# A change to a kernel

A Trainium2 kernel in raw Bass. Each change is traced through the code before it is run; then its result is given, and at the end why.

## The inputs

From the reference program:

~~~python
D_MODEL = 1024
BATCH = 1
SEQ = 256
DEPTH = 2
MEM_LEN = 256
EPS = 1e-6
CONV_A_WIDTH = D_MODEL // 2
CONV_A_KERNEL = 31
DIL_PATTERNS = ((128, 1), (512, 4), (2048, 16))
DIL_GROUPS = len(DIL_PATTERNS)
DIL_HEADS = 4
DIL_HEAD_DIM = 64
DIL_WIDTH = DIL_GROUPS * DIL_HEADS * DIL_HEAD_DIM
DIL_OUT = DIL_HEADS * DIL_HEAD_DIM
BLOCK = 128
SC_WIDTH = D_MODEL // 2
SC_KERNEL = 3
N_BRANCH = 3
OFF_A = 0
OFF_Q = OFF_A + 2 * CONV_A_WIDTH
OFF_K = OFF_Q + DIL_WIDTH
OFF_V = OFF_K + DIL_WIDTH
OFF_CB = OFF_V + DIL_WIDTH
OFF_CC = OFF_CB + SC_WIDTH
OFF_CH = OFF_CC + SC_WIDTH
OFF_G = OFF_CH + SC_WIDTH
N_IN = OFF_G + N_BRANCH * D_MODEL
XATTN_HEADS = 4
XATTN_HEAD_DIM = D_MODEL // XATTN_HEADS
D_FF = ((8 * D_MODEL // 3 + 255) // 256) * 256
N_EXPERTS = 8
TOP_K = 2
MOE_FF = 7 * D_MODEL // 2
N_DENSE = (DEPTH + 1) // 2
N_MOE = DEPTH // 2
kernel_name = "hybrid_conv_dilated_shortconv_moe_block"
_drawn_inputs = setup_inputs
def setup_inputs(seed: int = 0) -> dict:
    key = jax.random.key(seed)
    ks = iter(jax.random.split(key, 40))
    def nrm(shape, scale):
        return jax.random.normal(next(ks), shape, jnp.float32) * scale
    def gain(shape):
        return 1.0 + nrm(shape, 0.02)
    L = DEPTH
    return {
        "x": nrm((BATCH, SEQ, D_MODEL), 1.0),
        "mem": nrm((BATCH, MEM_LEN, D_MODEL), 1.0),
        "norm_mix_g": gain((L, D_MODEL)),
        "w_in": nrm((L, D_MODEL, N_IN), D_MODEL ** -0.5),
        "b_in": nrm((L, N_IN), 0.02),
        "a_conv_w": nrm((L, CONV_A_KERNEL, CONV_A_WIDTH), CONV_A_KERNEL ** -0.5),
        "a_conv_b": nrm((L, CONV_A_WIDTH), 0.02),
        "a_ln_g": gain((L, CONV_A_WIDTH)),
        "a_ln_b": nrm((L, CONV_A_WIDTH), 0.02),
        "a_w_out": nrm((L, CONV_A_WIDTH, D_MODEL), CONV_A_WIDTH ** -0.5),
        "b_w_out": nrm((L, DIL_OUT, D_MODEL), DIL_OUT ** -0.5),
        "c_conv_w": nrm((L, SC_KERNEL, SC_WIDTH), SC_KERNEL ** -0.5),
        "c_w_out": nrm((L, SC_WIDTH, D_MODEL), SC_WIDTH ** -0.5),
        "w_o": nrm((L, D_MODEL, D_MODEL), D_MODEL ** -0.5),
        "norm_x_g": gain((L, D_MODEL)),
        "norm_mem_g": gain((L, D_MODEL)),
        "xq_w": nrm((L, D_MODEL, D_MODEL), D_MODEL ** -0.5),
        "xk_w": nrm((L, D_MODEL, D_MODEL), D_MODEL ** -0.5),
        "xv_w": nrm((L, D_MODEL, D_MODEL), D_MODEL ** -0.5),
        "xo_w": nrm((L, D_MODEL, D_MODEL), D_MODEL ** -0.5),
        "norm_ffn_g": gain((L, D_MODEL)),
        "ffn_w1": nrm((N_DENSE, D_MODEL, D_FF), D_MODEL ** -0.5),
        "ffn_w3": nrm((N_DENSE, D_MODEL, D_FF), D_MODEL ** -0.5),
        "ffn_w2": nrm((N_DENSE, D_FF, D_MODEL), D_FF ** -0.5),
        "moe_router": nrm((N_MOE, D_MODEL, N_EXPERTS), D_MODEL ** -0.5),
        "moe_w1": nrm((N_MOE, N_EXPERTS, D_MODEL, MOE_FF), D_MODEL ** -0.5),
        "moe_w3": nrm((N_MOE, N_EXPERTS, D_MODEL, MOE_FF), D_MODEL ** -0.5),
        "moe_w2": nrm((N_MOE, N_EXPERTS, MOE_FF, D_MODEL), MOE_FF ** -0.5),
        "final_g": gain((D_MODEL,)),
    }
def setup_inputs(seed=0):
    import zlib
    import numpy as np
    out = dict(_drawn_inputs(seed))
    spreads = {}
    factors = {'a_ln_b': 2.807,
     'norm_x_g': 5.042,
     'norm_mem_g': 4.225,
     'final_g': 7.495,
     'norm_ffn_g': 3.41}
    for name, (base, spread) in spreads.items():
        noise = np.random.default_rng([zlib.crc32(name.encode()), seed]).standard_normal(out[name].shape)
        drawn = base * np.exp(spread * noise) if base else spread * noise
        out[name] = __import__('jax').numpy.asarray(drawn.astype(out[name].dtype))
    for name, factor in factors.items():
        out[name] = (out[name] * factor).astype(out[name].dtype)
    return out
~~~

## The kernel

This version passes the check below. Parts that the changes do not touch are left out, as marked.

~~~python
import concourse.bass as bass
from concourse import mybir
from contextlib import ExitStack
F32 = mybir.dt.float32
F32R = mybir.dt.float32r
BF16 = mybir.dt.bfloat16
U32 = mybir.dt.uint32
I32 = mybir.dt.int32
ALU = mybir.AluOpType
ACT = mybir.ActivationFunctionType
AX = mybir.AxisListType
P = 128
D = 1024
S = 256
DB = D // P
# ... lines 16 to 19 left out
AB = AW // P
KA, KC = 31, 3
GROUPS, HEADS, DH = 3, 4, 64
XH = 4
FF = 2816
FFB = FF // 256
NE, EFF = 8, 3584
FSTEPS = EFF // 512
SLOTS = 128
RAW, SPLIT = 6, 3
CW = 2048
NEG = -1e30
PLAN = [("agate", 0), ("aval", 0), ("agate", 1), ("aval", 1)]
# ... lines 33 to 38 left out
AT = {what: c for c, what in enumerate(PLAN)}
IN_BLOCK = {"aval": 0, "agate": 2, "q": 4, "k": 7, "v": 10, "cb": 13, "cc": 15, "ch": 17, "ga": 19, "gb": 23, "gc": 27}
C_FFN = len(PLAN)
# ... lines 42 to 48 left out
BASE = [0, 57 + 3 * FFB]
WT_BANK, XT_BANK, FINAL_BANK = (0, 1, 4, 5), (4, 5, 6, 1), (2, 3, 7, 0)
MOE = BASE[1] + 57
# ... lines 52 to 58 stand in the diff
    with ExitStack() as ctx:
        def sb(name, shape, dt=F32):
            return ctx.enter_context(nc.sbuf_tensor(name, shape, dt))
        def sem(name):
            return ctx.enter_context(nc.semaphore(name))
        raw = sb("raw", [P, RAW, CW])
        whi = sb("whi", [P, SPLIT, CW], F32R)
        wlo = sb("wlo", [P, SPLIT, CW], F32R)
        h_hl = sb("h_hl", [P, 2, DB, S], F32R)
        act_hl = sb("act_hl", [P, 4096], F32R)
        xT = sb("xT", [P, DB, S])
        memhat = sb("memhat", [P, DB, S])
        U = sb("U", [P, 14720])
        par = sb("par", [P, 4, P])
# ... lines 73 to 75 left out
        rstd = sb("rstd", [P, S])
        router = sb("router", [P, DB, NE])
        small = sb("small", [P, 36])
        bank = [ctx.enter_context(nc.psum_tensor(f"bank{i}", [P, 512], F32)) for i in range(8)]
# ... lines 80 to 89 left out
        def v(at, *shape):
            size = 1
            for s_ in shape:
                size *= s_
            ap = act_hl[:, at:at + size]
            return ap.rearrange("p (a b) -> p a b", a=shape[0]) if len(shape) == 2 else ap
        sq, hf = u(0, DB, S), u(2048, DB, S)
        qT, kT = u(0, 6, S), u(1536, 6, S)
        vtok = u(3072, TB, GROUPS * HEADS * DH)
        apad = u(4608, AB, KA - 1 + S)
        aacc, agate = u(5752, AB, S), u(5752, AB, S)
# ... lines 101 to 111 left out
        m_early = u(0, DB, S).bitcast(F32R)
        o_hi, o_lo = v(2048, 2, S), v(2560, 2, S)
        kx, qx = u(4096, DB, S), u(6144, DB, S)
        vx = u(8192, TB, D)
# ... lines 116 to 123 stand in the diff
        sel = u(6144, TB, NE, SLOTS)
        wsel = u(8448, TB, NE, SLOTS)
# ... lines 126 to 162 left out
        w_raw = [sem(f"w_raw{i}") for i in range(RAW)]
# ... lines 164 to 166 left out
        w_used = sem("w_used")
        in_par, in_x, in_mem, in_vb, in_rt = (sem(s_) for s_ in ("in_par", "in_x", "in_mem", "in_vb", "in_rt"))
# ... lines 169 to 172 left out
        x_ready = sem("x_ready")
# ... lines 174 to 177 left out
        ss_done = sem("ss_done")
        rt_ready = sem("rt_ready")
# ... lines 180 to 185 stand in the diff
        gated = sem("gated")
        pads = sem("pads")
# ... lines 188 to 190 left out
        ln_xc, ln_sq, ln_rt, ln_y = (sem(s_) for s_ in ("ln_xc", "ln_sq", "ln_rt", "ln_y"))
        a_f, a_hi_s, a_lo_s = sem("a_f"), sem("a_hi_s"), sem("a_lo_s")
        sc_done, mx_ready, pr_ready, pt_done, pT_ready, pv_done, o_ready = (
            sem(s_) for s_ in ("sc_done", "mx_ready", "pr_ready", "pt_done", "pT_ready", "pv_done", "o_ready"))
        oT_done, o_hi_s, o_lo_s = sem("oT_done"), sem("o_hi_s"), sem("o_lo_s")
        mg_hi_s, mg_lo_s = sem("mg_hi_s"), sem("mg_lo_s")
        xs_done, xm_ready, xp_ready, xn_ready, xpt_done, xpT_ready, xpv_done, xo_hi_s, xo_lo_s = (
            sem(s_) for s_ in ("xs_done", "xm_ready", "xp_ready", "xn_ready", "xpt_done", "xpT_ready",
                               "xpv_done", "xo_hi_s", "xo_lo_s"))
        z_ready = sem("z_ready")
        silu_s, g_s, g_hi_s, g_lo_s = sem("silu_s"), sem("g_s"), sem("g_hi_s"), sem("g_lo_s")
# ... lines 202 to 216 left out
        fo_done, fo_sq, fo_ms, fo_rt, fo_ready, out_sent = (
            sem(s_) for s_ in ("fo_done", "fo_sq", "fo_ms", "fo_rt", "fo_ready", "out_sent"))
# ... lines 219 to 221 left out
        def local(n):
            lay = int(n >= BASE[1])
            return lay, n - BASE[lay]
        def kind(n):
            return PLAN[local(n)[1]][0]
        def slot(n, r):
            return (n - EXTRAS * r) % RAW, (n - EXTRAS * r) // RAW + 1
        def landed(n):
            if EXTRA <= n < EXTRA + EXTRAS:
                return extra[n - EXTRA], w_extra[n - EXTRA], 16
            at, times = slot(n, int(n > EXTRA))
# ... lines 233 to 240 stand in the diff
                return x_ready, 12 * lay + (4 if kind(n) == "wo" else 8) + PLAN[c][1] + 1
            dense = [BASE[i] + k for i in range(LAYERS) for k in range(C_FFN) if PLAN[k][0] not in ("wo", "xo")]
            mine = by_vector(n)
            return (out_dve if mine else out_act), sum(1 for m in dense if m <= n and by_vector(m) == mine)
# ... lines 245 to 248 left out
        def _(sp):
            def load(at, src, wait=None, words=CW):
                if wait is not None:
                    sp.wait_ge(lo_ready, wait)
                sp.dma_start(raw[:, at, 0:words], src[:, 0:words]).then_inc(w_raw[at], 16)
# ... lines 254 to 333 left out
        def _(gp):
# ... lines 335 to 339 left out
            gp.affine_select(out=ident[:], in_=ident[:], compare_op=ALU.not_equal, fill=1.0, base=0,
                             pattern=[[-1, P]], channel_multiplier=1).then_inc(const, 1)
# ... lines 342 to 348 stand in the diff
                gp.memset(cpad[:, :, 0:KC - 1], 0.0).then_inc(pads, 1)
                if lay == 0:
# ... lines 351 to 357 stand in the diff
                        gp.tensor_tensor(sq[:, 2 * pair, :], sq[:, 2 * pair, :], sq[:, 2 * pair + 1, :], ALU.add)\
                          .then_inc(sq_sum, 1)
                        if pair:
                            gp.wait_ge(sq_sum, sums + 2 * pair)
                            gp.tensor_tensor(sq[:, 0, :], sq[:, 0, :], sq[:, 2 * pair, :], ALU.add).then_inc(sq_sum, 1)
# ... lines 363 to 402 left out
        def _(act):
            def split_at(src, arrived, value, n, used, words=CW):
                act.wait_ge(arrived, value)
                if used is not None:
                    act.wait_ge(w_used, used)
                act.activation(whi[:, n % SPLIT, 0:words], src[:, 0:words], ACT.Copy).then_inc(hi_ready, 1)
            def split(n):
                split_at(*landed(n), n, n - SPLIT + 1 if n >= SPLIT else None, used_words(n))
            def squares(q, pair):
                act.wait_ge(x_ready, 4 * q + pair + 1)
                if q and pair == 0:
                    act.wait_ge(ss_done, q)
                act.activation(sq[:, 2 * pair:2 * pair + 2, :], xT[:, 2 * pair:2 * pair + 2, :],
                               ACT.Square).then_inc(sq_ready, 1)
            def before_root():
                act.activation(small[:, 33:34], small[:, 32:33], ACT.Sqrt)
# ... lines 419 to 426 stand in the diff
            act.dma_start(prow[0:124, 0, :], b_in.rearrange("l (c p) -> (l c) p", p=P)).then_inc(in_par, 16)
# ... lines 428 to 430 left out
            for at, src in ((G_MIX, norm_mix_g), (G_X, norm_x_g), (G_MEM, norm_mem_g), (G_FFN, norm_ffn_g),
                            (A_CB, a_conv_b), (A_LG, a_ln_g), (A_LB, a_ln_b)):
                m = src.shape[0] * src.shape[1] // P
                act.dma_start(prow[at:at + m, 3, :], src.rearrange("l (c p) -> (l c) p", p=P)).then_inc(in_par, 16)
# ... lines 435 to 448 left out
            def bias(lay, cblock):
                return par[:, 0, 62 * lay + cblock:62 * lay + cblock + 1]
            def take(n, dst, func, lay, block_):
                src = bank[2 * (n % 2)]
                for i in range(2):
                    ins = act.activation(dst[i], src[:, 256 * i:256 * i + 256], func,
                                         bias=bias(lay, 2 * block_ + i))
# ... lines 456 to 464 left out
            def head_pT(lay, h):
# ... lines 466 to 468 left out
                act.activation(pT1[:, 2, :], bank[6][:, 0:256], ACT.Copy).then_inc(pT_ready, 1)
            def post(n):
                lay, c = local(n)
                b = BASE[lay]
                what, i = PLAN[c]
# ... lines 474 to 480 stand in the diff
                    take(n, [dst[:, 2 * i + k, :] for k in range(2)], ACT.Identity, lay, blk)
                elif what in ("q", "k"):
                    dst = qT if what == "q" else kT
                    take(n, [dst[:, 2 * i + k, :] for k in range(2)], ACT.Identity, lay, blk)
# ... lines 485 to 490 left out
                elif what in ("xk", "xq", "xv"):
                    src = bank[2 * (n % 2)][:].rearrange("p (a b) -> p a b", a=2)
                    dst = {"xk": kx[:, 2 * i:2 * i + 2, :], "xq": qx[:, 2 * i:2 * i + 2, :],
                           "xv": vx[:, :, 256 * i:256 * i + 256]}[what]
                    act.activation(dst, src, ACT.Copy).then_inc(out_act, 1)
# ... lines 496 to 501 stand in the diff
                    for k in range(4):
                        act.activation(memhat[:, 2 * k:2 * k + 2, :], bank[4 + k][:].rearrange("p (a b) -> p a b", a=2),
                                       ACT.Copy).then_inc(mT_ready, 1)
# ... lines 505 to 508 left out
                if n == 2:
                    act.wait_ge(mss_done, 1)
                    act.activation(rstd[:], bank[7][:, 0:256], ACT.Sqrt, bias=small[:, 32:33]).then_inc(mrt_ready, 1)
                if c == C_AT:
                    act.wait_ge(c_f, lay + 1)
                    act.activation(c_hi, cacc, ACT.Copy).then_inc(c_hi_s, 1)
# ... lines 515 to 540 left out
                if c == AT["xv", 2]:
                    for i in range(4):
                        act.wait_ge(xpt_done, 4 * lay + i + 1)
                        act.activation(pTx[:, 2 * i:2 * i + 2, :], bank[4 + i][:].rearrange("p (a b) -> p a b", a=2),
                                       ACT.Copy).then_inc(xpT_ready, 1)
                if c == AT["xv", 3]:
                    for i in range(4):
                        act.wait_ge(xpv_done, 4 * lay + i + 1)
                        act.activation(h_hl[:, 0, 2 * i:2 * i + 2, :], bank[4 + i][:].rearrange("p (a b) -> p a b", a=2),
# ... lines 550 to 560 stand in the diff
                if c == LN_AT[0]:
                    act.wait_ge(ln_xc, lay + 1)
                    act.activation(asq, aacc, ACT.Square).then_inc(ln_sq, 1)
                if c == LN_AT[1]:
                    act.wait_ge(ln_st, 2 * lay + 2)
                    act.activation(rstd[:], bank[LN_BANK[1]][:, 0:256], ACT.Sqrt, scale=float(D) / AW,
                                   bias=small[:, 32:33]).then_inc(ln_rt, 1)
                if c == LN_AT[1] + 1:
                    act.wait_ge(ln_y, lay + 1)
                    for k in range(AB):
                        ins = act.activation(asq[:, k, :], aacc[:, k, :], ACT.Silu,
                                             scale=par[:, 3, A_LG + 4 * lay + k:A_LG + 4 * lay + k + 1],
                                             bias=par[:, 3, A_LB + 4 * lay + k:A_LB + 4 * lay + k + 1])
                    ins.then_inc(a_f, 1)
                    act.wait_ge(a_f, lay + 1)
                    act.activation(a_hi, asq, ACT.Copy).then_inc(a_hi_s, 1)
                if c == MEM_AT[0]:
                    for half in range(2):
# ... lines 579 to 589 stand in the diff
                    post(n - SPLIT)
                    split(n)
                    after_split(n - SPLIT)
                if lay == 0:
                    f = b + C_FFN
                    for k in range(3):
# ... lines 596 to 620 stand in the diff
                        split(n + SPLIT)
# ... lines 622 to 634 left out
            def experts(r):
                first = MOE + NE * PER_E * r
# ... lines 637 to 709 left out
            for i in range(4):
# ... lines 711 to 713 left out
                if i % 2:
                    t = i // 2
                    act.wait_ge(fo_ms, t + 1)
                    act.activation(small[:, 6 + t:7 + t], small[:, 4 + t:5 + t], ACT.Sqrt, scale=1.0 / D,
                                   bias=small[:, 32:33]).then_inc(fo_rt, 1)
        @block.vector
        def _(dve):
            own = [0]
            def mine(ins):
                own[0] += 1
                ins.then_inc(dve_own, 1)
            def settled():
                dve.wait_ge(dve_own, own[0])
            def split_at(src, n, value, words=CW):
                dve.wait_ge(hi_ready, value)
                dve.tensor_tensor(wlo[:, n % SPLIT, 0:words], src[:, 0:words],
# ... lines 730 to 748 stand in the diff
                           .then_inc(h_lo_s, 1)
            dve.wait_ge(const, 5)
            mine(dve.tensor_scalar(ban[:, 0, :], dist, 0.0, NEG, ALU.is_lt, ALU.mult))
            mine(dve.tensor_scalar(ban[:, 1, :], dist, float(P), NEG, ALU.is_gt, ALU.mult))
            settled()
            mine(dve.tensor_tensor(mask[:, 0, :], ban[:, 0, :], ban[:, 1, :], ALU.add))
            for g, dilation in ((1, 4), (2, 16)):
# ... lines 756 to 760 left out
                settled()
            for i in range(4):
                dve.wait_ge(tr_done, 1 + i)
# ... lines 764 to 770 stand in the diff
                xb = xT[:, 2 * pair:2 * pair + 2, :]
                dve.tensor_tensor(xb, bank[2 * (n % 2)][:].rearrange("p (a b) -> p a b", a=2), xb, ALU.add)\
                   .then_inc(x_ready, 1)
            taps = [0, 0]
            def conv_a_ops(lay, count):
                for _ in range(count):
                    k, c = divmod(taps[0] - KA * AB * lay, AB)
                    w = par[:, 1 + lay, 4 * k + c:4 * k + c + 1]
                    src = apad[:, c, k:k + S]
# ... lines 780 to 822 left out
            def gate_out(n, k):
                what, i = PLAN[local(n)[1]]
                to = (merged if what == "cout" else gates)[:, 4 * i + 2 * k:4 * i + 2 * k + 2, :]
                return dve.tensor_tensor(to, bank[2 * (n % 2) + k][:].rearrange("p (a b) -> p a b", a=2), to, ALU.mult)
            def add_out(pair):
                to = merged[:, 2 * pair:2 * pair + 2, :]
                dve.tensor_tensor(to, gates[:, 2 * pair:2 * pair + 2, :], to, ALU.add).then_inc(gated, 1)
            def post(n):
                lay, c = local(n)
                b = BASE[lay]
# ... lines 833 to 849 stand in the diff
                    dve.tensor_tensor(vtok[:, :, 256 * i:256 * i + 256], src[:].rearrange("p (a b) -> p a b", a=2),
                                      vbias[:, 256 * i:256 * i + 256].unsqueeze(1).to_broadcast([P, TB, 256]), ALU.add)\
# ... lines 852 to 857 stand in the diff
                    s_, val = taken(b + AT[gate, 2 if alone else 2 * i + 1])
                    dve.wait_ge(s_, val)
                    if not alone:
                        mine(gate_out(n, 1))
                    gate_out(n, 0).then_inc(out_dve, 1)
                    if what != "cout":
                        s_, val = taken(n)
                        dve.wait_ge(s_, val)
# ... lines 866 to 869 left out
                elif (what, i) == ("ga", 3):
                    s_, val = taken(n)
# ... lines 872 to 918 left out
                if c == LN_AT[1] + 1:
# ... lines 920 to 922 left out
                    dve.tensor_tensor(aacc, aacc, rstd[:].unsqueeze(1).to_broadcast([P, AB, S]), ALU.mult).then_inc(ln_y, 1)
                if c == LN_AT[1] + 2:
                    dve.wait_ge(a_hi_s, lay + 1)
                    dve.tensor_tensor(a_lo, asq, a_hi.bitcast(F32), ALU.subtract).then_inc(a_lo_s, 1)
                if c in MEM_AT[1:]:
                    half = MEM_AT.index(c) - 1
                    dve.wait_ge(m_early_s, 2 * lay + half + 1)
                    dve.tensor_tensor(m_lo[:, 4 * half:4 * half + 4, :], hf[:, 4 * half:4 * half + 4, :],
                                      m_early[:, 4 * half:4 * half + 4, :].bitcast(F32), ALU.subtract).then_inc(m_lo_s, 1)
                if c == AT["ga", 3]:
                    for pair in range(4):
                        pr = slice(2 * pair, 2 * pair + 2)
                        dve.wait_ge(mg_hi_s, 4 * lay + pair + 1)
                        dve.tensor_tensor(h_hl[:, 1, pr, :], merged[:, pr, :], h_hl[:, 0, pr, :].bitcast(F32), ALU.subtract)\
# ... lines 937 to 943 stand in the diff
                        mine(dve.tensor_reduce(small[:, 24 + 2 * i:26 + 2 * i],
                                               bank[4 + i][:].rearrange("p (a b) -> p a b", a=2), AX.X, ALU.max))
                        settled()
                        dve.tensor_scalar(small[:, 8 + 2 * i:10 + 2 * i], small[:, 24 + 2 * i:26 + 2 * i], -1.0 / 16, None,
                                          ALU.mult).then_inc(xm_ready, 2)
# ... lines 949 to 956 left out
                if c == AT["xv", 3]:
                    for i in range(4):
                        dve.wait_ge(xo_hi_s, 4 * lay + i + 1)
                        dve.tensor_tensor(h_hl[:, 1, 2 * i:2 * i + 2, :], bank[4 + i][:].rearrange("p (a b) -> p a b", a=2),
# ... lines 961 to 1002 stand in the diff
                        post(n)
                        split(n + SPLIT)
# ... lines 1005 to 1143 left out
            for t in range(TB):
# ... lines 1145 to 1150 left out
                for i in range(2):
                    dve.scalar_tensor_tensor(yout[:, t, 512 * i:512 * i + 512], bank[FINAL_BANK[2 * t + i]][:],
                                             small[:, 6 + t:7 + t], gfin[:, 512 * i:512 * i + 512],
                                             op0=ALU.mult, op1=ALU.mult).then_inc(fo_ready, 1)
        @block.tensor
        def _(pe):
# ... lines 1157 to 1159 left out
                return pe.matmul(o, st[1], mv[0], start=False, stop=stop, **kw)
            def wt(n, k, cols, at, width):
# ... lines 1162 to 1174 stand in the diff
                    if o and midway:
                        midway()
                    for k in range(DB):
# ... lines 1178 to 1184 stand in the diff
                free(n)
                for t in range(TB):
                    for k in range(DB):
# ... lines 1188 to 1190 left out
                ins.then_inc(w_used, 1)
# ... lines 1192 to 1199 left out
            def chunk_out(n, hi, lo, kb, midway=None):
# ... lines 1201 to 1208 left out
                ins.then_inc(w_used, 1)
# ... lines 1210 to 1213 left out
            def norm_pair(q, pair):
                if q in SUMMED and pair < 3:
                    if pair == 2:
                        pe.wait_ge(sq_sum, 5 * SUMMED.index(q) + 5)
                        pe.matmul(norm_bank(q)[:, 0:256], ones[:], sq[:, 0, :], start=True, stop=False)
                    return
                pe.wait_ge(sq_ready, 4 * q + pair + 1)
                for k in (2 * pair, 2 * pair + 1):
# ... lines 1222 to 1227 stand in the diff
                        c, t = 2 * i + k // 2, k % 2
                        ins = pe.transpose(bank[banks[i]][:, P * k:P * k + P], src[:, t, P * c:P * c + P], ident[:])
# ... lines 1230 to 1233 left out
            pe.wait_ge(in_par, 11 * 16)
            for t in range(4):
# ... lines 1236 to 1243 stand in the diff
                    pe.wait_ge(s_, val)
                for g in range(GROUPS):
# ... lines 1246 to 1275 left out
            for lay in range(LAYERS):
                b = BASE[lay]
                for c, (what, i) in enumerate(PLAN):
# ... lines 1279 to 1298 left out
                                                   otok[:, t, P * i:P * i + P], ident[:])
                        ins.then_inc(oT_done, 1)
# ... lines 1301 to 1307 stand in the diff
                            s_, val = taken(b + cc)
                            pe.wait_ge(s_, val)
# ... lines 1310 to 1324 left out
                    if c == AT["xo", 0]:
                        s_, val = taken(b + AT["xv", 3])
# ... lines 1327 to 1353 left out
                    elif what == "aout":
                        pe.wait_ge(a_lo_s, lay + 1)
                        chunk_out(n, a_hi, a_lo, AB)
# ... lines 1357 to 1363 stand in the diff
                    elif (what, i) == ("wo", 0):
                        chunk_in(n, (mg_lo_s, 4 * lay))
                    elif (what, i) == ("xq", 0):
                        chunk_in(n, (h_lo_s, 12 * lay + 4))
                    elif (what, i) == ("xo", 0):
# ... lines 1369 to 1412 stand in the diff
                    ins = pe.transpose(bank[i][:, P * k:P * k + P], hf[:, c, P * (i // 2):P * (i // 2) + P], ident[:])
# ... lines 1414 to 1464 left out
                def up(c, e, o):
                    n0 = first + c
                    half = c % 2
                    pe.wait_ge(lo_ready, PER_E * e + n0 + 1)
                    for k in range(4):
                        tok = tuple(a[:, P * (4 * half + k):P * (4 * half + k) + P] for a in (he_hi, he_lo))
                        ins = three(o, tok, wt(n0, k, 512, 0, 512), half == 0 and k == 0, half == 1 and k == 3)
                    ins.then_inc(w_used, 1)
# ... lines 1473 to 1477 left out
                def down(c, e, f, half, k_e):
                    n0 = first + c
                    pe.wait_ge(lo_ready, PER_E * e + n0 + 1)
                    if half == 0:
                        pe.wait_ge(e_lo, k_e + f + 1)
                    for k in range(2):
                        at = P * (2 * half + k)
                        hid = (eT_hi[:, at:at + P], eT_lo[:, at:at + P])
                        for o in range(2):
                            ins = three(bank[4 + o][:], hid, wt(n0, k, D, 512 * o, 512), f == 0 and half == 0 and k == 0,
                                        f == FSTEPS - 1 and half == 1 and k == 1)
                    ins.then_inc(w_used, 1)
# ... lines 1490 to 1599 left out
    for lay in range(LAYERS):
# ... lines 1601 to 1603 left out
        for c, (what, i) in enumerate(PLAN):
# ... lines 1605 to 1654 left out
~~~

## The check

Each version is built for the chip and then run in the instruction-level simulator with its race detector on. The run must end, and the outputs must be finite and agree with the reference within bounds. A version can fail by a data race, a semaphore race, a deadlock, NaN or inf, wrong values, a read of memory that it has not written, or a refusal by the build. The simulator fills memory that was never written with NaN and refuses most reads of bytes that still belong to an earlier tile.

## Change 1, to the kernel above

~~~diff
--- before.py
+++ after.py
@@ -52,7 +52,8 @@
 PER_E = 6 * FSTEPS
 EXTRAS = 3
 EXTRA = MOE + NE * PER_E - EXTRAS
-SUMMED = (1, 2, 4, 5)
+SUMMED = (1, 2, 3, 4, 5)
+UNSCALED = (2, 3)
 G_MIX, G_X, G_MEM, G_FFN, A_CB, A_LG, A_LB, C_CW = 0, 16, 32, 48, 64, 72, 80, 88
 def trunk(nc, x, mem, norm_mix_g, b_in, a_conv_w, a_conv_b, a_ln_g, a_ln_b, c_conv_w, norm_x_g, norm_mem_g,
           norm_ffn_g, moe_router, final_g, stream, out):
@@ -116,8 +117,9 @@
         probx = u(10240, XH * TB, S)
         pTx = u(12288, XH * TB, S)
         m_hi, m_lo = v(0, DB, S), v(2048, DB, S)
+        xg_hi, xg_lo = v(0, DB, S), v(2048, DB, S)
         sil, gf = u(4096, 2, 512), u(5120, 2, 512)
-        g_hi, g_lo = v(0, 2, 512), v(1024, 2, 512)
+        g_hi, g_lo = (v(1536, 512), v(1024, 512)), (v(3584, 512), v(3072, 512))
         zerosf = u(6144, 256)
         zeros = zerosf.bitcast(BF16)
         htok = u(4096, TB, D)
@@ -180,6 +182,8 @@
         hf_ready = sem("hf_ready")
         h_hi_s = sem("h_hi_s")
         h_lo_s = sem("h_lo_s")
+        xg_hi_s, xg_lo_s, a_sig, gate_raw, ff_done = (
+            sem(s_) for s_ in ("xg_hi_s", "xg_lo_s", "a_sig", "gate_raw", "ff_done"))
         mf_ready, m_early_s, m_hi_s, m_lo_s = sem("mf_ready"), sem("m_early_s"), sem("m_hi_s"), sem("m_lo_s")
         out_act = sem("out_act")
         out_dve = sem("out_dve")
@@ -233,8 +237,13 @@
             return raw[:, at, :], w_raw[at], 16 * times
         def used_words(n):
             return 1024 if local(n)[1] < len(PLAN) and kind(n) == "bout" else CW
+        def unscaled(n):
+            lay, c = local(n)
+            return 3 * lay in UNSCALED and c < 4
+        def gain(q):
+            return (G_MIX, G_X, G_FFN)[q % 3] + 8 * (q // 3)
         def by_vector(n):
-            return kind(n) in ("aval", "ch", "v", "cout", "bout", "aout")
+            return kind(n) in ("aval", "ch", "v", "cout", "bout", "aout") or (unscaled(n) and kind(n) == "agate")
         def taken(n):
             lay, c = local(n)
             if kind(n) in ("wo", "xo"):
@@ -342,7 +351,7 @@
             for lay in range(LAYERS):
                 b = BASE[lay]
                 if lay:
-                    gp.wait_ge(h_lo_s, 16)
+                    gp.wait_ge(g_lo_s, FFB)
                 else:
                     gp.wait_ge(tr_done, 5)
                 gp.memset(apad[:, :, 0:KA - 1], 0.0).then_inc(pads, 1)
@@ -351,7 +360,7 @@
                     for k in range(4):
                         gp.wait_ge(msq_ready, k + 1)
                         gp.tensor_tensor(msq[:, 2 * k, :], msq[:, 2 * k, :], msq[:, 2 * k + 1, :], ALU.add).then_inc(msq_sum, 1)
-                for q in (3 * lay + 1, 3 * lay + 2):
+                for q in (1, 2, 3) if lay == 0 else (4, 5):
                     sums = 5 * SUMMED.index(q)
                     for pair in range(3):
                         gp.wait_ge(sq_ready, 4 * q + pair + 1)
@@ -419,8 +428,14 @@
             def root(q):
                 act.wait_ge(ss_done, q + 1)
                 act.activation(rstd[:], norm_bank(q)[:, 0:256], ACT.Sqrt, bias=small[:, 32:33]).then_inc(rt_ready, 1)
-            def norm_hi(q):
-                for pair in range(4):
+            def raw_hi(q, pair):
+                act.wait_ge(x_ready, 4 * q + pair + 1)
+                for c in (2 * pair, 2 * pair + 1):
+                    ins = act.activation(xg_hi[:, c, :], xT[:, c, :], ACT.Copy,
+                                         scale=par[:, 3, gain(q) + c:gain(q) + c + 1])
+                ins.then_inc(xg_hi_s, 1)
+            def norm_hi(q, pairs=range(4)):
+                for pair in pairs:
                     act.wait_ge(hf_ready, 4 * q + pair + 1)
                     act.activation(h_hl[:, 0, 2 * pair:2 * pair + 2, :], hf[:, 2 * pair:2 * pair + 2, :],
                                    ACT.Copy).then_inc(h_hi_s, 1)
@@ -474,7 +489,14 @@
                 act.wait_ge(w_used, n + 1)
                 if what in IN_BLOCK:
                     blk = IN_BLOCK[what] + i
-                if what == "agate":
+                if what == "agate" and unscaled(n):
+                    s_, val = taken(n)
+                    act.wait_ge(s_, val)
+                    for k in range(2):
+                        to = agate[:, 2 * i + k, :]
+                        ins = act.activation(to, to, ACT.Sigmoid, bias=bias(lay, 2 * blk + k))
+                    ins.then_inc(a_sig, 1)
+                elif what == "agate":
                     take(n, [agate[:, 2 * i + k, :] for k in range(2)], ACT.Sigmoid, lay, blk)
                 elif what in ("cb", "cc"):
                     dst = cb if what == "cb" else ccv
@@ -496,6 +518,8 @@
                 elif what == "wo":
                     squares(3 * lay + 1, i)
                 elif what == "xo":
+                    if lay == 0:
+                        raw_hi(2, i)
                     squares(3 * lay + 2, i)
                 if n == 0:
                     act.wait_ge(tr_done, 9)
@@ -550,11 +574,15 @@
                                        ACT.Copy).then_inc(xo_hi_s, 1)
                 if c == AT["xo", 3]:
                     before_root()
+                    if lay == 0:
+                        split(b + C_FFN + 2)
                     root(3 * lay + 2)
                     if lay == 0:
                         norm_hi(2)
             def after_split(n):
                 lay, c = local(n)
+                if unscaled(n) and c < 2:
+                    norm_hi(3 * lay, (2 * c, 2 * c + 1))
                 for h in range(HEADS):
                     if c == HEAD_AT[h]:
                         head_exp(lay, h)
@@ -579,11 +607,15 @@
                         act.wait_ge(mf_ready, 2 * lay + half + 1)
                         act.activation(m_early[:, 4 * half:4 * half + 4, :], hf[:, 4 * half:4 * half + 4, :],
                                        ACT.Copy).then_inc(m_early_s, 1)
-            def ffn_act(i, j, f0):
-                act.wait_ge(w_used, f0)
-                act.activation(sil[:, j, :], bank[2 * j][:], ACT.Silu).then_inc(silu_s, 1)
+            def ffn_act(i, j, f0, first=False):
+                if first:
+                    act.wait_ge(gate_raw, 1)
+                    act.activation(sil[:, j, :], sil[:, j, :], ACT.Silu).then_inc(silu_s, 1)
+                else:
+                    act.wait_ge(w_used, f0)
+                    act.activation(sil[:, j, :], bank[2 * j][:], ACT.Silu).then_inc(silu_s, 1)
                 act.wait_ge(g_s, i + 1)
-                act.activation(g_hi[:, j, :], gf[:, j, :], ACT.Copy).then_inc(g_hi_s, 1)
+                act.activation(g_hi[j], gf[:, j, :], ACT.Copy).then_inc(g_hi_s, 1)
             for lay in range(LAYERS):
                 b = BASE[lay]
                 for n in range(b + SPLIT, b + C_FFN):
@@ -596,25 +628,29 @@
                         post(f - 3 + k)
                         if k < 2:
                             split(f + k)
-                    with act.Fori(0, (FFB - 1) // 2) as i:
+                    def steps(i, first):
                         for c in range(6):
                             n0 = f + 2 + c
                             if c == 2:
-                                ffn_act(2 * i, 0, 6 * i + f + 2)
+                                ffn_act(2 * i, 0, 6 * i + f + 2, first)
                             if c == 4:
                                 ffn_act(2 * i + 1, 1, 6 * i + n0 - 2)
-                            split_at(raw[:, n0 % RAW, :], w_raw[n0 % RAW], 16 * i + 16 * (n0 // RAW + 1), n0,
-                                     6 * i + n0 - SPLIT + 1)
+                            if c or not first:
+                                split_at(raw[:, n0 % RAW, :], w_raw[n0 % RAW], 16 * i + 16 * (n0 // RAW + 1), n0,
+                                         6 * i + n0 - SPLIT + 1)
+                    steps(0, True)
+                    with act.Fori(1, (FFB - 1) // 2) as i:
+                        steps(i, False)
                     split(f + 3 * FFB - 1)
                     ffn_act(FFB - 1, 0, f + 3 * FFB - 2)
                     split(BASE[1])
                     split(BASE[1] + 1)
                     for i in range(4):
+                        raw_hi(3, i)
                         squares(3, i)
                     before_root()
+                    split(BASE[1] + 2)
                     root(3)
-                    norm_hi(3)
-                    split(BASE[1] + 2)
                 else:
                     for n in range(MOE - SPLIT, MOE):
                         post(n)
@@ -730,19 +766,25 @@
                                   whi[:, n % SPLIT, 0:words].bitcast(F32), ALU.subtract).then_inc(lo_ready, 1)
             def split(n):
                 split_at(landed(n)[0], n, n + 1, used_words(n))
-            def normalise(q, gain, parts):
+            def raw_lo(q, pair):
+                dve.wait_ge(xg_hi_s, 4 * UNSCALED.index(q) + pair + 1)
+                for c in (2 * pair, 2 * pair + 1):
+                    ins = dve.scalar_tensor_tensor(xg_lo[:, c, :], xT[:, c, :], par[:, 3, gain(q) + c:gain(q) + c + 1],
+                                                   xg_hi[:, c, :].bitcast(F32), op0=ALU.mult, op1=ALU.subtract)
+                ins.then_inc(xg_lo_s, 1)
+            def reciprocal_root(q):
                 dve.wait_ge(rt_ready, q + 1)
                 mine(dve.reciprocal(rstd[:], rstd[:]))
-                if q == 0:
-                    split(0)
+            def normalise(q, parts, pairs=range(4)):
                 settled()
-                for pair in range(5):
-                    if pair < 4:
+                pairs = list(pairs)
+                for pair in pairs + [pairs[-1] + 1]:
+                    if pair in pairs:
                         for c in (2 * pair, 2 * pair + 1):
-                            ins = dve.scalar_tensor_tensor(hf[:, c, :], xT[:, c, :], par[:, 3, gain + c:gain + c + 1],
+                            ins = dve.scalar_tensor_tensor(hf[:, c, :], xT[:, c, :], par[:, 3, gain(q) + c:gain(q) + c + 1],
                                                            rstd[:], op0=ALU.mult, op1=ALU.mult)
                         ins.then_inc(hf_ready, 1)
-                    if pair and parts:
+                    if pair > pairs[0] and parts:
                         dve.wait_ge(h_hi_s, 4 * q + pair)
                         pr = slice(2 * pair - 2, 2 * pair)
                         dve.tensor_tensor(h_hl[:, 1, pr, :], hf[:, pr, :], h_hl[:, 0, pr, :].bitcast(F32), ALU.subtract)\
@@ -764,7 +806,9 @@
                 dve.tensor_copy(xT[:, 2 * i:2 * i + 2, :], bank[1 + i][:].rearrange("p (a b) -> p a b", a=2))\
                    .then_inc(x_ready, 1)
             dve.wait_ge(par_ready, 1)
-            normalise(0, G_MIX, True)
+            reciprocal_root(0)
+            split(0)
+            normalise(0, True)
             split(1)
             split(2)
             def residual(n, lay, pair):
@@ -833,17 +877,26 @@
                 what, i = PLAN[c]
                 src = bank[2 * (n % 2)]
                 dve.wait_ge(w_used, n + 1)
-                if what in ("aval", "ch"):
-                    s_, val = taken(n - 1)
-                    dve.wait_ge(s_, val)
+                if what == "agate" and unscaled(n):
+                    dve.tensor_tensor(agate[:, 2 * i:2 * i + 2, :], src[:].rearrange("p (a b) -> p a b", a=2),
+                                      rstd[:].unsqueeze(1).to_broadcast([P, 2, S]), ALU.mult).then_inc(out_dve, 1)
+                elif what in ("aval", "ch"):
                     dve.wait_ge(pads, 2 * (lay + 1))
+                    if unscaled(n):
+                        mine(dve.tensor_tensor(apad[:, 2 * i:2 * i + 2, KA - 1:], src[:].rearrange("p (a b) -> p a b", a=2),
+                                               rstd[:].unsqueeze(1).to_broadcast([P, 2, S]), ALU.mult))
+                        settled()
+                        dve.wait_ge(a_sig, 2 * UNSCALED.index(3 * lay) - 2 + i + 1)
+                    else:
+                        s_, val = taken(n - 1)
+                        dve.wait_ge(s_, val)
                     for k in range(2):
                         at = 2 * i + k
                         dst = apad[:, at, KA - 1:] if what == "aval" else cpad[:, at, KC - 1:]
                         gate = (agate if what == "aval" else ccv)[:, at, :]
                         col = 62 * lay + 2 * (IN_BLOCK[what] + i) + k
-                        ins = dve.scalar_tensor_tensor(dst, src[:, 256 * k:256 * k + 256], par[:, 0, col:col + 1], gate,
-                                                       op0=ALU.add, op1=ALU.mult)
+                        ins = dve.scalar_tensor_tensor(dst, dst if unscaled(n) else src[:, 256 * k:256 * k + 256],
+                                                       par[:, 0, col:col + 1], gate, op0=ALU.add, op1=ALU.mult)
                     ins.then_inc(out_dve, 1)
                 elif what == "v":
                     dve.wait_ge(in_vb, 16 * (lay + 1))
@@ -852,6 +905,8 @@
                        .then_inc(out_dve, 1)
                 elif what in ("wo", "xo"):
                     residual(n, lay, i)
+                    if what == "xo" and lay == 0 and i:
+                        raw_lo(2, i - 1)
                 elif what in ("cout", "bout", "aout"):
                     gate = {"cout": "gc", "bout": "gb", "aout": "ga"}[what]
                     alone = (what, i) == ("aout", 1)
@@ -937,7 +992,8 @@
                            .then_inc(mg_lo_s, 1)
                 if c == AT["wo", 3] + 1:
                     dve.wait_ge(m_lo_s, 2 * lay + 2)
-                    normalise(3 * lay + 1, G_X + 8 * lay, True)
+                    reciprocal_root(3 * lay + 1)
+                    normalise(3 * lay + 1, True)
                 if c == AT["xv", 0]:
                     for i in range(4):
                         dve.wait_ge(xs_done, 4 * lay + i + 1)
@@ -961,42 +1017,72 @@
                                           h_hl[:, 0, 2 * i:2 * i + 2, :].bitcast(F32), ALU.subtract).then_inc(xo_lo_s, 1)
                 if c == AT["xo", 3]:
                     if lay == 0:
+                        raw_lo(2, 3)
+                        split(b + C_FFN + 2)
                         dve.memset(zerosf, 0.0).then_inc(z_ready, 1)
-                    normalise(3 * lay + 2, G_FFN + 8 * lay, lay == 0)
-            def ffn_dve(i, j):
-                dve.wait_ge(silu_s, i + 1)
-                dve.tensor_tensor(gf[:, j, :], bank[2 * j + 1][:], sil[:, j, :], ALU.mult).then_inc(g_s, 1)
+                    reciprocal_root(3 * lay + 2)
+                    normalise(3 * lay + 2, lay == 0)
+            def ffn_dve(i, j, first=False):
+                if first:
+                    scale = rstd[:].unsqueeze(1).to_broadcast([P, 2, S])
+                    pair = [t[:].rearrange("p (a b) -> p a b", a=2) for t in (bank[0], bank[1])]
+                    dve.wait_ge(w_used, BASE[0] + C_FFN + 1)
+                    dve.tensor_tensor(sil[:, j, :].rearrange("p (a b) -> p a b", a=2), pair[0], scale, ALU.mult)\
+                       .then_inc(gate_raw, 1)
+                    dve.wait_ge(w_used, BASE[0] + C_FFN + 2)
+                    mine(dve.tensor_tensor(gf[:, j, :].rearrange("p (a b) -> p a b", a=2), pair[1], scale, ALU.mult))
+                    settled()
+                    dve.wait_ge(silu_s, 1)
+                    dve.tensor_tensor(gf[:, j, :], gf[:, j, :], sil[:, j, :], ALU.mult).then_inc(g_s, 1)
+                else:
+                    dve.wait_ge(silu_s, i + 1)
+                    dve.tensor_tensor(gf[:, j, :], bank[2 * j + 1][:], sil[:, j, :], ALU.mult).then_inc(g_s, 1)
                 dve.wait_ge(g_hi_s, i + 1)
-                dve.tensor_tensor(g_lo[:, j, :], gf[:, j, :], g_hi[:, j, :].bitcast(F32), ALU.subtract).then_inc(g_lo_s, 1)
+                dve.tensor_tensor(g_lo[j], gf[:, j, :], g_hi[j].bitcast(F32), ALU.subtract).then_inc(g_lo_s, 1)
+            def after_split(n):
+                lay, c = local(n)
+                if unscaled(n) and c < 2:
+                    normalise(3 * lay, True, (2 * c, 2 * c + 1))
             for lay in range(LAYERS):
                 b = BASE[lay]
                 for n in range(b + SPLIT, b + C_FFN):
                     post(n - SPLIT)
                     split(n)
+                    after_split(n - SPLIT)
                 if lay == 0:
                     f = b + C_FFN
                     for k in range(3):
                         post(f - 3 + k)
                         if k < 2:
                             split(f + k)
-                    with dve.Fori(0, (FFB - 1) // 2) as i:
+                    def steps(i, first):
                         for c in range(6):
                             n0 = f + 2 + c
                             if c == 2:
-                                ffn_dve(2 * i, 0)
+                                ffn_dve(2 * i, 0, first)
                             if c == 4:
                                 ffn_dve(2 * i + 1, 1)
-                            split_at(raw[:, n0 % RAW, :], n0, 6 * i + n0 + 1)
+                            if c or not first:
+                                split_at(raw[:, n0 % RAW, :], n0, 6 * i + n0 + 1)
+                    steps(0, True)
+                    with dve.Fori(1, (FFB - 1) // 2) as i:
+                        steps(i, False)
                     split(f + 3 * FFB - 1)
                     ffn_dve(FFB - 1, 0)
                     split(BASE[1])
-                    split(BASE[1] + 1)
                     for i in range(4):
-                        dve.wait_ge(w_used, BASE[1])
+                        if i < 3:
+                            dve.wait_ge(ff_done, i + 1)
+                        else:
+                            dve.wait_ge(w_used, BASE[1])
                         xb = xT[:, 2 * i:2 * i + 2, :]
                         dve.tensor_tensor(xb, bank[4 + i][:].rearrange("p (a b) -> p a b", a=2), xb, ALU.add)\
                            .then_inc(x_ready, 1)
-                    normalise(3, G_MIX + 8, True)
+                        if i:
+                            raw_lo(3, i - 1)
+                    raw_lo(3, 3)
+                    split(BASE[1] + 1)
+                    reciprocal_root(3)
                     split(BASE[1] + 2)
                 else:
                     for n in range(MOE - SPLIT, MOE):
@@ -1162,13 +1248,14 @@
                 return tuple(w[:, n % SPLIT, k * cols + at:k * cols + at + width] for w in (whi, wlo))
             def parts(hi, lo, k):
                 return hi[:, k, :], lo[:, k, :]
-            h_hi, h_lo = h_hl[:, 0, :, :], h_hl[:, 1, :, :]
+            h_parts, xg_parts = (h_hl[:, 0, :, :], h_hl[:, 1, :, :]), (xg_hi, xg_lo)
+            h_hi, h_lo = h_parts
             def free(n):
                 lay, c = local(n)
                 if c >= 2:
                     s_, val = taken(n - 2)
                     pe.wait_ge(s_, val)
-            def chunk_in(n, parts_ready=None, midway=None):
+            def chunk_in(n, parts_ready=None, midway=None, of=h_parts):
                 pe.wait_ge(lo_ready, n + 1)
                 free(n)
                 for o in range(2):
@@ -1178,7 +1265,7 @@
                         if parts_ready and o == 0 and k % 2 == 0:
                             pe.wait_ge(parts_ready[0], parts_ready[1] + k // 2 + 1)
                         ins = three(bank[2 * (n % 2)][:, 256 * o:256 * o + 256], wt(n, k, 256, 128 * o, 128),
-                                    parts(h_hi, h_lo, k), k == 0, k == DB - 1)
+                                    parts(*of, k), k == 0, k == DB - 1)
                 ins.then_inc(w_used, 1)
             def chunk_tok(n, hi, lo):
                 pe.wait_ge(lo_ready, n + 1)
@@ -1222,6 +1309,9 @@
                     ins = pe.matmul(norm_bank(q)[:, 0:256], ones[:], sq[:, k, :], start=k == 0, stop=k == DB - 1)
                 if pair == 3:
                     ins.then_inc(ss_done, 1)
+            def norm(q):
+                for pair in range(4):
+                    norm_pair(q, pair)
             def turn_in(src, banks):
                 for i in range(4):
                     for k in range(4):
@@ -1236,8 +1326,7 @@
                 rows = 112 if t == 3 else 124
                 ins = pe.transpose(bank[0][:, P * t:P * t + rows], prow[0:rows, t, :], ident[0:rows, 0:rows])
             ins.then_inc(tr_done, 1)
-            for pair in range(4):
-                norm_pair(0, pair)
+            norm(0)
             def scores(lay, h):
                 if h == 0:
                     s_, val = taken(BASE[lay] + AT["k", 2])
@@ -1301,7 +1390,7 @@
                     for pair in range(4):
                         if c == AT["wo", pair] + 2:
                             norm_pair(3 * lay + 1, pair)
-                        if c == AT["xo", pair] + 2:
+                        if lay and c == AT["xo", pair] + 2:
                             norm_pair(3 * lay + 2, pair)
                     if c == AT["xv", 1]:
                         for cc in (AT["xk", 3], AT["xq", 3]):
@@ -1357,7 +1446,10 @@
                     elif what == "bout":
                         pe.wait_ge(o_lo_s, lay + 1)
                         chunk_out(n, o_hi, o_lo, 2, mean_sum if c == LN_AT[0] + 1 else None)
-                    elif c == 0:
+                    elif unscaled(n):
+                        chunk_in(n, (xg_lo_s, 4 * UNSCALED.index(3 * lay)) if c == 0 else None,
+                                 (lambda: norm(3 * lay)) if c == 0 else None, xg_parts)
+                    elif c == (4 if 3 * lay in UNSCALED else 0):
                         chunk_in(n, (h_lo_s, 12 * lay))
                     elif c == LN_AT[1] + 1:
                         chunk_in(n, midway=square_sum)
@@ -1369,44 +1461,51 @@
                         chunk_in(n, (xo_lo_s, 4 * lay))
                     else:
                         chunk_in(n)
-                for pair in (2, 3):
-                    norm_pair(3 * lay + 2, pair)
+                if lay:
+                    for pair in (2, 3):
+                        norm_pair(3 * lay + 2, pair)
                 if lay == 0:
                     f = b + C_FFN
-                    def up(n0, value, bk, new=False):
+                    def up(n0, value, bk, of=h_parts, parts_ready=None, midway=None):
                         pe.wait_ge(lo_ready, value)
                         for o in range(2):
+                            if o and midway:
+                                midway()
                             for k in range(DB):
-                                if new and o == 0 and k % 2 == 0:
-                                    pe.wait_ge(h_lo_s, 8 + k // 2 + 1)
+                                if parts_ready and o == 0 and k % 2 == 0:
+                                    pe.wait_ge(parts_ready[0], parts_ready[1] + k // 2 + 1)
                                 ins = three(bank[bk][:, 256 * o:256 * o + 256], wt(n0, k, 256, 128 * o, 128),
-                                            parts(h_hi, h_lo, k), k == 0, k == DB - 1)
+                                            parts(*of, k), k == 0, k == DB - 1)
                         ins.then_inc(w_used, 1)
-                    def down(n0, value, steps, j):
+                    def down(n0, value, steps, j, last=False):
                         pe.wait_ge(lo_ready, value)
                         pe.wait_ge(g_lo_s, steps)
                         for o in range(DB):
                             for k in range(2):
-                                hid = tuple(a[:, j, 256 * k:256 * k + 256] for a in (g_hi, g_lo))
+                                hid = tuple(a[j][:, 256 * k:256 * k + 256] for a in (g_hi, g_lo))
                                 ins = three(bank[4 + o // 2][:, 256 * (o % 2):256 * (o % 2) + 256],
                                             wt(n0, k, D, P * o, P), hid, False, False,
                                             skip_group_check=True)
+                            if last and o % 2 and o < DB - 1:
+                                ins.then_inc(ff_done, 1)
                         ins.then_inc(w_used, 1)
-                    up(f, f + 1, 0, True)
-                    up(f + 1, f + 2, 1)
+                    up(f, f + 1, 0, xg_parts, (xg_lo_s, 0), lambda: norm(2))
+                    up(f + 1, f + 2, 1, xg_parts)
                     pe.wait_ge(z_ready, 1)
+                    pe.wait_ge(rt_ready, 3)
                     for o in range(4):
                         pe.matmul(bank[4 + o][:], zeros[:, 0:P], zeros, start=True, stop=False, skip_group_check=True)
-                    with pe.Fori(0, (FFB - 1) // 2) as i:
+                    def steps(i, first):
                         for j in (1, 2):
                             c = 3 * (j - 1)
                             bk = 2 * (j % 2)
-                            up(f + 2 + c, 6 * i + f + 3 + c, bk)
+                            up(f + 2 + c, 6 * i + f + 3 + c, bk, parts_ready=(h_lo_s, 8) if first and j == 1 else None)
                             up(f + 3 + c, 6 * i + f + 4 + c, bk + 1)
                             down(f + 4 + c, 6 * i + f + 5 + c, 2 * i + j, (j - 1) % 2)
-                    down(f + 3 * FFB - 1, f + 3 * FFB, FFB, (FFB - 1) % 2)
-                    for pair in range(4):
-                        norm_pair(3, pair)
+                    steps(0, True)
+                    with pe.Fori(1, (FFB - 1) // 2) as i:
+                        steps(i, False)
+                    down(f + 3 * FFB - 1, f + 3 * FFB, FFB, (FFB - 1) % 2, True)
             def rows(i):
                 for k in range(4):
                     c = 4 * (i % 2) + k
~~~

### Trace

1. The diff, in order.
 - Constants: `SUMMED` gains 3; `UNSCALED = (2, 3)`.
 - Views: `xg_hi`/`xg_lo` over all of `act_hl`; `g_hi`/`g_lo` become pairs at 1536/1024 and 3584/3072.
 - Semaphores: `xg_hi_s, xg_lo_s, a_sig, gate_raw, ff_done`.
 - Helpers: `unscaled`, `gain`; `by_vector` takes layer 1's agate.
 - GpSimd: pads wait on `g_lo_s`; sums for q = 1, 2, 3, then 4, 5.
 - ScalarE: `raw_hi`; sigmoid in place; FFN step 0 peeled; `split(59)` and `split(BASE[1] + 2)` moved earlier.
 - VectorE: `raw_lo`; scaling by `rstd` on evacuation; peeled step; `ff_done` waits.
 - TensorE: q = 2 norm matmuls move from the xo chunks into `up(f)`, and q = 3 into layer 1's chunk 0; the first two ups and the first four layer-1 chunks read `xg_parts`; `up` loses `new`.

2. Index facts. `BASE[1] = 57 + 3*FFB` and `f = b + C_FFN`, so C_FFN = 57, FFB = 11, BASE[1] = 90. The old loop ran `norm_pair` at `AT["xo", pair] + 2`, leaving pairs 2 and 3 for after the loop, so xo 1 is at 54. The xo chunks are 53, 54, 55, 56. `chunk_in` writes `bank[2 * (n % 2)]`, giving banks 2, 0, 2, 0. Chunk 56 leaves its result in bank 0, and `residual(56)` reads bank 0 on VectorE.

3. g buffers against `xg`. The last down has j = 10 % 2 = 0, so it reads `act_hl` 1536..2047 and 3584..4095. `raw_hi(3, 3)` writes 1536..2047 after x_ready 16, which follows `w_used` BASE[1], the end of that down. Pairs 0 to 2 write 0..1535; `g_hi[1]` there was last read by an earlier down, and `ff_done` comes from the last one. The `raw_lo` writes follow the same x_ready chain. Closed. At the front, `g_hi[0]` is written after g_s 1, which follows `w_used` 59, when both ups have finished reading `xg`. Closed.

4. Does moving agate to VectorE break counts? In layer 1 chunks 90 to 93 all count in `out_dve`, and each `post` increments it once. ScalarE's branch increments `a_sig` instead, twice in all. The aval wait is 2*1 - 2 + i + 1 = i + 1, which matches. `free(92)` waits for taken(90), the VectorE read of bank 0. Closed.

5. GpSimd order. q = 3 waits for sq_ready 13 upward, raised after the FFN. Then layer 1 waits for g_lo_s 11, already met. The pads are waited on only in `post(91)`. TensorE's q = 3 wait is 5*2 + 5 = 15, equal to the third group's end. No cycle. apad (4608..5751) overlays sil and gf, whose last reads precede g_lo_s 11. Closed.

6. The first up. Is bank 0 free when TensorE writes it? The call is `up(f, f + 1, 0, xg_parts, (xg_lo_s, 0), lambda: norm(2))`. Before the first matmul it executes `pe.wait_ge(lo_ready, 58)` and, at k = 0, `pe.wait_ge(xg_lo_s, 1)`. There is no `free` in it. The matmul is start=True on `bank[0][:, 0:256]`.

7. When is lo_ready 58 reached? VectorE runs post(53), split(56); then k = 0: post(54), split(57); k = 1: post(55), split(58); k = 2: post(56). split(57) raises lo_ready to 58, two posts before `residual(56)`. ScalarE's split(57) needs w_used 57 - 3 + 1 = 55, which is xo 1 complete. So 58 can be reached before chunk 56 even runs.

8. When is xg_lo_s 1 reached? `post(54)` has i = 1 and calls `raw_lo(2, 0)`, ahead of split(57) in VectorE's program. It waits for xg_hi_s 1, raised by ScalarE's `raw_hi(2, 0)` in post(53) after x_ready 9. Values 2 and 3 come from post(55) and from post(56) after its residual. Only k = 4 waits for 3, so k = 0 to 3 carry no order against `residual(56)`.

9. Does an earlier TensorE wait cover it? `free(56)` waits for taken(54), the previous content of bank 0, not for chunk 56. The old code then ran `norm_pair(2, 2)` and `norm_pair(2, 3)`; the latter waited for sq_ready 12, hence x_ready 12, the residual of xo 3. The old `up` also waited for h_lo_s 9, behind the whole norm. Both waits are gone for layer 0: the pairs stand under `if lay:` and `norm(2)` runs midway, after the o = 0 matmuls.

10. Trip by hand. TensorE finishes chunk 56 and raises w_used to 57. VectorE, waiting in post(56) on w_used 57, starts its read of bank 0, all 512 columns. TensorE, with lo_ready ≥ 58 and xg_lo_s ≥ 1 already met or obtainable without that read, issues a start=True matmul into columns 0..255 of bank 0. Nothing orders the pair. The Trainium skill's PSUM page says that TensorE writing and VectorE reading one bank × quadrant at once raises a collision and corrupts the reader; it requires a semaphore guard by bank. If VectorE is still busy in post(55) or split(58), TensorE may even overwrite the result before it is read.

11. Do TensorE and VectorE stay live there? xg_lo_s 4 comes from `raw_lo(2, 3)` after post(56); ScalarE's split(59) needs w_used 57; `root(2)` needs ss_done 3 from midway of up(57). sq_sum needs 5*1 + 5 = 10 and GpSimd supplies it. No deadlock hides the race.

12. `rstd` for q = 3. `reciprocal_root(3)` is followed by `split(92)` and then post(90), which reads `rstd` with no `settled()`. The only `settled()` comes later in `normalise`. The w_used 91 wait depends on split(90), issued before the reciprocal, so it does not order the two. One VectorE instruction intervenes; the vector page says that this removed the stale read in measurement, but there is still no semaphore edge. This is a second possible race, met later.

13. Peeled FFN step. gate_raw 1 precedes the in-place Silu, silu_s 1 precedes the product, and `settled()` covers the scaled gf. The zeroing of banks 4 to 7 waits for rt_ready 3. Closed. norm_bank's definition is left out, so its bank in `norm(3)` is not judged.

14. Weighing. The ring, counts and liveness hold. The first fault met is in layer 0, at the boundary from xo 3 to the FFN: TensorE's write to bank 0 in `up(f)` and VectorE's read in `residual(56)` have no order on any schedule, because the removed waits were the only link. The unsettled `rstd` read in layer 1 ranks behind it. The forecast is a data race on PSUM bank 0.

Verdict before the run: it fails with a data race (chance of passing: 4 in 100).

### Result

The version failed with a data race.

~~~text
PsumBankConflict: PSUM bank conflict (core 0): DVE READ(bank0) and the earlier PE WRITE(bank0) both use PSUM bank 0, partitions 0-31, and nothing orders them: the earlier instruction is PE instruction #2907 and engine DVE is only synchronized with PE instructions through #2895.
Prior Instruction I-8968 :  PE Matmult out=[dt.float32@bank0_set:[[512, 128], [1, 256]]] in=[dt.float32r@act_hl_set+768:[[4096, 128], [1, 256]], dt.float32r@wlo_set+768:[[6144, 128], [1, 128]]] start_tensor_calc=False stop_tensor_calc=False tile_size=(128, 128) tile_position=(0, 0) 
Current Instruction I-4225 : DVE TensorTensor wait:S[w_used]>=57 out=[dt.float32@xT_set+1536:[[2048, 128], [1, 512]]] in=[dt.float32@bank0_set:[[512, 128], [1, 512]], dt.float32@xT_set+1536:[[2048, 128], [1, 512]]] op=AluOpType.add  update:S[x_ready]++1
~~~

## Trying a fix

Steps 6 to 10 found this: PE #2907 is likely `up(f)`'s opening group, and I-4225 is `residual(56)`, waiting for `w_used` 57. The bank 0 write needs a wait for that read, `x_ready` 12. Step 12's unsettled `rstd` is mended too.

~~~diff
--- before.py
+++ after.py
@@ -1085,4 +1085,5 @@
                     reciprocal_root(3)
                     split(BASE[1] + 2)
+                    settled()
                 else:
                     for n in range(MOE - SPLIT, MOE):
@@ -1490,4 +1491,6 @@
                                 ins.then_inc(ff_done, 1)
                         ins.then_inc(w_used, 1)
+                    s_, val = taken(f - 1)
+                    pe.wait_ge(s_, val)
                     up(f, f + 1, 0, xg_parts, (xg_lo_s, 0), lambda: norm(2))
                     up(f + 1, f + 2, 1, xg_parts)
~~~

`taken(f - 1)` is `x_ready` 12, raised by the read of bank 0 itself, so `up(f)` follows it. VectorE reaches that read on `w_used` 57 and splits already supplied, so no cycle arises. `settled()` puts the reciprocal before `post(90)`. No count changes. The remaining risk is a hidden conflict over the left-out `norm_bank` or a view overlay; the printed waits appear to cover those. Chance of passing: 82 in 100.

The patched version passed the check.

The message settles what the try called likely: `act_hl_set+768` and `wlo_set+768` are the k = 3, o = 0 operands of chunk 57, and #2907 is the twelfth matmul after #2895. The pass confirms that the wait for `x_ready` 12 cures the bank 0 fault; the patched version was not run on a chip. It gives up the overlap of k = 0 to 3 of the first `up` with the residual. Waiting there for `xg_lo_s` 4 before k = 0 would also do, with more order. No run tested the `settled()` hunk alone, so step 12's race is not proven.

## Why change 1 failed

The rule is the guard by bank of the Trainium skill's PSUM page: the last reader of a bank comes before the next matmul into it. Before the change layer 0's `sq_ready` 12 and `h_lo_s` 9 stood on TensorE's path, both behind the residual of xo 3. A chip could be harmed (not run): such a collision raises an error and spoils reads, and an early overwrite destroys columns 0 to 255 of xo 3's result; the o = 1 half still follows `sq_ready` 12 in `norm(2)`.

The trace in hindsight. The forecast was right. Steps 7 to 10 decided it: their `lo_ready` and `xg_lo_s` counts recount correctly.

Step 5 is false in "The pads are waited on only in `post(91)`": the branch for `("aval", "ch")` waits in every such post; in layer 1, 91 is merely the first. Step 12 is false in "The only `settled()` comes later in `normalise`": `post(91)` also calls it. Step 1 is false in that the old q = 2 norm matmuls stood in the xo chunks: for a q in `SUMMED`, `norm_pair` returned at once for pairs 0 and 1, and pairs 2 and 3 ran after the loop. Step 11 is false in placing `raw_lo(2, 3)` after `post(56)`: it runs inside `post(56)`, after the residual. None of these changes a conclusion.

No message names the unordered `rstd` read of step 12. Step 13 left the bank of `norm(3)` open, since `norm_bank` is left out; the pass raises no conflict there.

To carry over. When work such as a norm is taken off the path before a matmul, list the waits that went with it and check that another still orders the last reader of each PSUM bank before the first matmul into it.
